# A change to a kernel

A Trainium2 kernel in raw Bass. Each change is traced through the code before it is run; then its result is given, and at the end why.

## The inputs

From the reference program:

~~~python
D_MODEL = 1024
BATCH = 1
SEQ = 2048
DEPTH = 1
DEC_BATCH = 8
DEC_SEQ = 1
PAST_LEN = 4096
PAGE_SIZE = 128
D_MIX = D_MODEL
D_ATT = D_MIX // 2
D_POOL = D_MIX - D_ATT
N_HEADS = 8
V_DIM = D_ATT // N_HEADS
NOPE_DIM = 64
ROPE_DIM = 32
QK_DIM = NOPE_DIM + ROPE_DIM
Q_LORA = 256
KV_LORA = 128
ROPE_BASE = 10000.0
POOL_WINDOWS = (2, 4, 8, 16)
N_POOL_GROUPS = len(POOL_WINDOWS)
POOL_GROUP = D_POOL // N_POOL_GROUPS
POOL_PREV = max(POOL_WINDOWS) - 1
Q_BLOCK = 128
EPS = 1e-6
SM_SCALE = QK_DIM ** -0.5
OFF_Q = 0
OFF_KV = OFF_Q + Q_LORA
OFF_KR = OFF_KV + KV_LORA
OFF_GA = OFF_KR + ROPE_DIM
OFF_U = OFF_GA + D_ATT
OFF_GP = OFF_U + D_POOL
D_IN = OFF_GP + D_POOL
kernel_name = "hymba_mla_pool_decode_step"
_drawn_inputs = setup_inputs
def setup_inputs(seed: int = 0) -> dict:
    key = jax.random.key(seed)
    ks = jax.random.split(key, 32)
    n_pages = PAST_LEN // PAGE_SIZE
    n_pool_pages = (DEC_BATCH * n_pages * 5) // 4
    f32 = jnp.float32
    nrm = lambda k, shp, s=1.0: jax.random.normal(k, shp, f32) * s
    perm = jax.random.permutation(ks[7], n_pool_pages)[: DEC_BATCH * n_pages]
    return {
        "x_prompt": nrm(ks[0], (BATCH, SEQ, D_MODEL)),
        "x_sample": nrm(ks[1], (DEC_BATCH, DEC_SEQ, D_MODEL)),
        "c_prompt": nrm(ks[2], (BATCH, D_MODEL)),
        "c_sample": nrm(ks[3], (DEC_BATCH, D_MODEL)),
        "cache_ckv": nrm(ks[4], (DEPTH, n_pool_pages, PAGE_SIZE, KV_LORA)),
        "cache_krope": nrm(ks[5], (DEPTH, n_pool_pages, PAGE_SIZE, ROPE_DIM)),
        "state_pool": nrm(ks[6], (DEPTH, DEC_BATCH, POOL_PREV, D_POOL)),
        "page_table": perm.reshape(DEC_BATCH, n_pages).astype(jnp.int32),
        "ada_w": nrm(ks[8], (DEPTH, D_MODEL, 3 * D_MODEL), D_MODEL ** -0.5),
        "ada_b": nrm(ks[9], (DEPTH, 3 * D_MODEL), 0.02),
        "norm_w": 1.0 + nrm(ks[10], (DEPTH, D_MODEL), 0.02),
        "w_in": nrm(ks[11], (DEPTH, D_MODEL, D_IN), D_MODEL ** -0.5),
        "q_norm_w": 1.0 + nrm(ks[12], (DEPTH, Q_LORA), 0.02),
        "w_uq": nrm(ks[13], (DEPTH, Q_LORA, N_HEADS, QK_DIM), Q_LORA ** -0.5),
        "kv_norm_w": 1.0 + nrm(ks[14], (DEPTH, KV_LORA), 0.02),
        "w_uk": nrm(ks[15], (DEPTH, KV_LORA, N_HEADS, NOPE_DIM), KV_LORA ** -0.5),
        "w_uv": nrm(ks[16], (DEPTH, KV_LORA, N_HEADS, V_DIM), KV_LORA ** -0.5),
        "w_pool": nrm(ks[17], (DEPTH, N_POOL_GROUPS, POOL_GROUP, POOL_GROUP), POOL_GROUP ** -0.5),
        "b_pool": nrm(ks[18], (DEPTH, N_POOL_GROUPS, POOL_GROUP), 0.01),
        "pool_scale": 1.0 + nrm(ks[19], (DEPTH, D_POOL), 0.05),
        "w_out": nrm(ks[20], (DEPTH, D_MIX, D_MODEL), D_MIX ** -0.5),
        "final_norm_w": 1.0 + nrm(ks[21], (D_MODEL,), 0.02),
    }
def setup_inputs(seed=0):
    import zlib
    import numpy as np
    out = dict(_drawn_inputs(seed))
    spreads = {}
    factors = {'cache_ckv': 7.106,
     'cache_krope': 8.0,
     'norm_w': 3.021,
     'q_norm_w': 8.0,
     'kv_norm_w': 8.075,
     'b_pool': 8.0,
     'pool_scale': 3.213,
     'final_norm_w': 7.661}
    for name, (base, spread) in spreads.items():
        noise = np.random.default_rng([zlib.crc32(name.encode()), seed]).standard_normal(out[name].shape)
        drawn = base * np.exp(spread * noise) if base else spread * noise
        out[name] = __import__('jax').numpy.asarray(drawn.astype(out[name].dtype))
    for name, factor in factors.items():
        out[name] = (out[name] * factor).astype(out[name].dtype)
    return out
~~~

## The kernel

This version passes the check below. Parts that the changes do not touch are left out, as marked.

~~~python
from contextlib import ExitStack
import numpy as np
import concourse.bass as bass
from concourse import mybir
F32 = mybir.dt.float32
F32R = mybir.dt.float32r
BF16 = mybir.dt.bfloat16
I32 = mybir.dt.int32
U32 = mybir.dt.uint32
ALU = mybir.AluOpType
ACT = mybir.ActivationFunctionType
AX = mybir.AxisListType
P = 128
D = 1024
KC = D // P
S = 2048
NB = S // P
DB = 8
NC = DB + 1
H = 8
NOPE, ROPE, VD = 64, 32, 64
QK = NOPE + ROPE
QL, KVL = 256, 128
QC = QL // P
DATT = H * VD
DPOOL = 512
NG = 4
PREV = 15
OFF_KV, OFF_KR, OFF_GA = QL, QL + KVL, QL + KVL + ROPE
DIN = OFF_GA + DATT + 2 * DPOOL
LA = OFF_GA
# ... lines 32 to 35 left out
NPG, PG = 32, 128
QTR = 4
TPP = PG // QTR
MASKED = -1e30
BASE = 16896
GRP = 4
NGRP = NB // GRP
# ... lines 43 to 45 left out
        self.nc, self.at = nc, start
# ... lines 47 to 71 left out
def build(nc, t, o):
# ... lines 73 to 83 left out
    den_d = nc.dram_tensor("den_scratch", (H, S), F32, kind="Internal").ap()
    rden_d = nc.dram_tensor("rden_scratch", (H, S), F32, kind="Internal").ap()
    gate_att_cols = gate_att_d.rearrange("g p s -> p g s")
    keep = Map(nc, BASE)
    ident = keep("ident", [P, P], F32)
# ... lines 89 to 97 left out
    after_keep = keep.at
# ... lines 99 to 102 left out
    with ExitStack() as ctx:
# ... lines 104 to 107 left out
        def sem(name):
            return stage_semaphore(nc, sems, "front_" + name)
# ... lines 110 to 133 left out
        lat_c = m("lat_cols", [P, 3, P], F32)
# ... lines 135 to 182 left out
        tab_in, bw_in = sem("tab_in"), sem("bw_in")
# ... lines 184 to 755 left out
    VW = VD + 1
    tiles = [(I, j) for I in range(NGRP) for j in range(GRP * I + GRP)]
    chunks = [(I, r, c) for I in range(NGRP) for r in range(GRP) for c in range(I + 1)]
    NT, NCH = len(tiles), len(chunks)
    assert NT % 4 == 0 and NCH % 2 == 0
    def tile_cols(k):
        I, j = tiles[k]
# ... lines 763 to 792 left out
    LASTG = NGRP - 1
# ... lines 794 to 802 stand in the diff
    new_col = stay("s_new_col", [P, DB], F32)
    gate = stay("gate", [P, D], F32)
    qabs = stay("s_qabs", [P, DB, H], F32)
    qr = stay("s_qr", [P, DB, GRP, H], F32)
# ... lines 807 to 823 stand in the diff
        nc.alloc_semaphore("out_lo_ready"))
# ... lines 825 to 828 left out
    den_rows = den_d.rearrange("h (i n s) -> h i n s", i=NGRP, s=P)
    rden_rows = rden_d.rearrange("h (i n s) -> h i n s", i=NGRP, s=P)
    LOADS = 5
    def load_cols(eng, raw, gate, rec, cols, landed):
        eng.dma_start(raw[:, 0:NG, :], att_cols[:, :, cols]).then_inc(landed, 16)
        eng.dma_start(raw[:, NG:, :], pool_cols[:, :, cols]).then_inc(landed, 16)
        eng.dma_start(gate[:], gate_att_cols[:, :, cols]).then_inc(landed, 16)
        for k in range(2):
            eng.dma_start(rec[k * VD:(k + 1) * VD], rden_pairs[k, :, cols].partition_broadcast(VD)).then_inc(landed, 16)
# ... lines 838 to 851 left out
    with ExitStack() as ctx:
# ... lines 853 to 856 left out
        def sem(name):
            return stage_semaphore(nc, sems, "att_" + name)
# ... lines 859 to 861 left out
        lat_hi = m("lat_hi", [P, 3, S], F32R)
        v = m("v", [P, NB, H, VW], F32)
        VS = NB * VW + P - VW
        rope = m("rope", [P, S], F32)
        q32 = m("q32", [P, 2, 512], F32)
        rot = m("att_rot", [P, 512], F32)
        wq_raw = m("wq_raw", [P, QC, P], F32)
# ... lines 869 to 882 stand in the diff
        early_map = Map(nc, m.at)
# ... lines 884 to 887 left out
        kr = early_map("kr_rows", [P, NB, ROPE], F32)
        kr_cols = early_map("kr_cols", [P, S], F32)
        tmp = Map(nc, ck_at)
        state_at = tmp.at
        state = tmp("state", [DB, sum((2 << g) - 1 for g in range(NG)), P], F32)
        wuk_t = Map(nc, state_at)("s_wuk_t", [NOPE, H, P], F32)
        wuq_s = tmp("s_wuq", [P, QC, H * QK], F32)
# ... lines 895 to 899 left out
        lat_c = tmp("s_lat_c", [P, 3, DB], F32)
        krt = tmp("s_krt", [ROPE, DB], F32)
        qrow = tmp("s_q", [DB, H, QK], F32)
        qn_c = tmp("s_qn_c", [NOPE, H, DB], F32)
        page_i = tmp("s_page_i", [DB, NPG], I32)
        page_f = tmp("s_page_f", [DB, NPG], F32)
        page_c = tmp("s_page_c", [NPG, DB], F32)
        spread = tmp("s_spread", [NPG, P], F32)
        quarter = tmp("s_quarter", [P, 1], F32)
        pool_c = tmp("s_pool_c", [P, NG, DB], F32)
# ... lines 910 to 917 stand in the diff
        lat_in = [sem(f"lat_in{c}") for c in range(NGRP)]
# ... lines 919 to 923 left out
        q_done, k_done, q_read, q32_ready, q_hi_ready, q_lo_ready, k_hi_ready, k_kept = (
            sem("q_done"), sem("k_done"), sem("q_read"), sem("q32_ready"), sem("q_hi_ready"), sem("q_lo_ready"),
            sem("k_hi_ready"), sem("k_kept"))
        chunk_done, chunk_read, negm_ready, m_turned, m_kept = (
            sem("chunk_done"), sem("chunk_read"), sem("negm_ready"), sem("m_turned"), sem("m_kept"))
        scores_done, exp_done, pv_done = sem("scores_done"), sem("exp_done"), sem("pv_done")
        p_lo_ready = [sem("p_lo_ready0"), sem("p_lo_ready1")]
        vh_hi_ready, vh_ready, ot_ready = sem("vh_hi_ready"), sem("vh_ready"), sem("ot_ready")
        att_out = [sem("att_out0"), sem("att_out1")]
        wuq = t["w_uq"].rearrange("a (c p) h d -> p (a c) h d", p=P)
        wuk = t["w_uk"].rearrange("a k h d -> k (a h) d")
# ... lines 935 to 945 stand in the diff
        setup_pe, setup_dve, pool_pe, pool_dve = sem("setup_pe"), sem("setup_dve"), sem("pool_pe"), sem("pool_dve")
# ... lines 947 to 956 stand in the diff
            return ps_s[:, n % 2, :] if is_first(g) and n % 4 >= 2 else ps_p[:, n % 2, :]
        block = ctx.enter_context(nc.Block())
        @block.sync
        def _(sp):
            def load_weights(g):
                one = ds(g, 1)
                sp.dma_start(wq_raw[:, :, 0:QK].unsqueeze(2), wuq[:, :, one, :]).then_inc(wq_in, 16)
# ... lines 964 to 966 left out
            def store(h, I):
                sp.wait_ge(ot_ready, NGRP * h + I + 1)
                cols = slice(I * 512, (I + 1) * 512)
                sp.dma_start(att_heads[:, ds(h, 1), cols], ot[0:VD, I % 2, :].unsqueeze(1)).then_inc(att_out[I % 2], 16)
                sp.dma_start(den_heads[:, ds(h, 1), cols], ot[VD:VW, I % 2, :].unsqueeze(1)).then_inc(att_out[I % 2], 16)
            def store_last():
                sp.wait_ge(ot_ready, NGRP * H)
                cols = slice(LASTG * 512, S)
# ... lines 975 to 986 stand in the diff
                sp.dma_start(quarter[:], t["c_quarter"]).then_inc(page_in, 16)
                sp.dma_start(z[:], zs_d[0:DB, :]).then_inc(z_in, 16)
                sp.dma_start(qn_w[:, 0:QL], t["q_norm_w"].rearrange("a n -> (a n)").partition_broadcast(DB)).then_inc(s_tab_in, 16)
                sp.dma_start(qn_w[:, QL:], t["kv_norm_w"].rearrange("a n -> (a n)").partition_broadcast(DB)).then_inc(s_tab_in, 16)
                sp.dma_start(tab[:], t["c_rope_sample"].rearrange("t b r -> b t r")).then_inc(s_tab_in, 16)
                at = 0
                for g in range(NG):
                    w = 2 << g
                    sp.dma_start(state[:, at:at + w - 1, :], prev[:, PREV + 1 - w:, g * P:(g + 1) * P]).then_inc(state_in, 16)
                    at += w - 1
                sp.dma_start(wuq_s[:], t["w_uq"].rearrange("a (c p) h d -> p (a c) (h d)", p=P)).then_inc(s_w_in, 16)
                sp.dma_start(wuk_s[:], t["w_uk"].rearrange("a k h d -> (a k) (h d)")).then_inc(s_w_in, 16)
                sp.dma_start(wp_s[:], t["w_pool"].rearrange("a g c d -> c (a g) d")).then_inc(s_w_in, 16)
                sp.dma_start(rows[:, 0, :], t["b_pool"].rearrange("a g c -> (a g c)").partition_broadcast(DB)).then_inc(rows_in, 16)
                sp.dma_start(rows[:, 1, :], t["pool_scale"].rearrange("a c -> (a c)").partition_broadcast(DB)).then_inc(rows_in, 16)
                sp.dma_start(gate[:], gate_d[DB, :].partition_broadcast(P)).then_inc(gate_in, 16)
# ... lines 1003 to 1036 stand in the diff
                cols = slice(c * 512, (c + 1) * 512)
# ... lines 1038 to 1040 left out
                    sp.dma_start(wv_raw[:], t["w_uv"].rearrange("a k h d -> (a k) (h d)")).then_inc(wv_in, 16)
# ... lines 1042 to 1047 stand in the diff
        @block.scalar
        def _(act):
            def prepare(g, slot, c):
                cols = slice(c * 512, (c + 1) * 512)
                act.wait_ge(k_done, NGRP * g + c + 1)
                act.activation(kk[slot][0][0:NOPE, cols], ps_k[0:NOPE, :], ACT.Copy).then_inc(k_hi_ready, 1)
# ... lines 1054 to 1078 left out
            def keep_out(h, I):
# ... lines 1080 to 1082 left out
                act.activation(ot[0:VW, I % 2, :], ps_o[0:VW, I % 2, :], ACT.Copy).then_inc(ot_ready, 1)
            def wo_high(c):
                act.wait_ge(wo_in[c], 16)
                act.activation(wo[0][:, c, :], wo_raw[:, c, :], ACT.Copy).then_inc(wo_hi_ready, 1)
            def first_high():
                act.wait_ge(out_gated, 1)
                act.activation(first_hi[:], first_raw[:], ACT.Copy).then_inc(out_hi_ready, 1)
# ... lines 1090 to 1098 stand in the diff
                    if exists(h + 1, H):
# ... lines 1100 to 1145 left out
        def _(pool):
# ... lines 1147 to 1161 left out
            def values_low(g, slot):
                pool.wait_ge(vh_hi_ready, g + 1)
                hi, lo = (part[:, 0:NB * VW].rearrange("p (n c) -> p n c", c=VW) for part in vh[slot])
                pool.tensor_tensor(lo, v[:, :, ds(g, 1), :].squeeze(2), hi.bitcast(F32), ALU.subtract).then_inc(vh_ready, 1)
            def split(h, k):
                n = tile_cols(k)[1]
                pool.wait_ge(exp_done, NT * h + k + 1)
                pool.tensor_tensor(ph[1][:, k % 4, 0:n], pt[:, k % 2, 0:n], ph[0][:, k % 4, 0:n].bitcast(F32),
# ... lines 1170 to 1176 stand in the diff
                pool.wait_ge(gate_divided, 1)
                pool.tensor_tensor(first_raw[:, 0:NG, :], first_raw[:, 0:NG, :], first_gate[:], ALU.mult).then_inc(out_gated, 1)
            def first_low():
                pool.wait_ge(out_hi_ready, 1)
                pool.tensor_tensor(first_lo[:], first_raw[:], first_hi[:].bitcast(F32), ALU.subtract).then_inc(out_lo_ready, 1)
            def clear():
                pool.wait_ge(q_lo_ready, NGRP * H)
                pool.memset(qr[:], 0.0)
                pool.memset(qa_s[:], 0.0)
# ... lines 1186 to 1211 stand in the diff
                                q_low(h + 1, 1 - e, n)
                        if k == 14:
                            values_low(h + 1, 1 - e)
                    if k == NT // 2 and exists(h + 2, H):
# ... lines 1216 to 1236 left out
        def _(dve):
# ... lines 1238 to 1264 left out
            def split(h, k):
                n = tile_cols(k)[1]
                dve.wait_ge(exp_done, NT * h + k + 1)
                dve.tensor_tensor(ph[1][:, k % 4, 0:n], pt[:, k % 2, 0:n], ph[0][:, k % 4, 0:n].bitcast(F32),
                                  ALU.subtract).then_inc(p_lo_ready[0], 1)
            step = [0]
            def kept(ins):
# ... lines 1272 to 1292 stand in the diff
                    dve.tensor_tensor(s_rot[:, 0, 0:16], z[:, OFF_KR + 16:LA], tab[:, 1, 0:16], ALU.mult)
# ... lines 1294 to 1373 stand in the diff
                    if exists(h + 1, H):
                        for what, n in side[k]:
                            if what == "prepare":
                                prepare(h + 1, 1 - e, n)
                            elif what == "maxima":
# ... lines 1379 to 1392 stand in the diff
                dve.tensor_tensor(lat_lo[:, :, cols], lat_t[:, :, cols], lat_hi[:, :, cols].bitcast(F32),
                                  ALU.subtract).then_inc(lat_lo_ready[0], 1)
# ... lines 1395 to 1405 left out
        def _(pe):
# ... lines 1407 to 1462 left out
            def values(h, e, k):
                I, j = tiles[k]
                c0, n = tile_cols(k)
                pe.wait_ge(exp_done, NT * h + k + 1)
                pe.wait_ge(p_lo_ready[k % 2], NT // 2 * h + k // 2 + 1)
                if k == 0:
                    pe.wait_ge(vh_ready, h + 1)
                if j == 0 and exists(NGRP * h + I - 2, NGRP * H):
                    pe.wait_ge(ot_ready, NGRP * h + I - 1)
# ... lines 1472 to 1539 stand in the diff
                    if exists(h + 1, H):
# ... lines 1541 to 1593 left out
        last = isinstance(s, int) and s == DB - 1
        stride = 1 if last else 2
        items = {j: 1 + stride * j for j in range(CACHED)}
        at = dict(score0=items[ROUNDS[0]], score1=1 + stride * CACHED)
        at.update(prev_total=9 if last else 14, prev_divide=11 if last else 16)
# ... lines 1599 to 1604 left out
    with ExitStack() as ctx:
# ... lines 1606 to 1609 left out
        def sem(name):
            return stage_semaphore(nc, sems, "out_" + name)
        sems += cache_in + [out_r_in0, out_gated, out_hi_ready, out_lo_ready, att_last]
# ... lines 1613 to 1619 stand in the diff
        negm = mo2("s_negm", [1, GRP, QTILE], F32)
        bias = mo2("s_bias", [P, 1], F32)
        dsum = mo2("s_dsum", [P, 2], F32)
        osum = mo2("s_osum", [P, KVL], F32)
        dpick = mo2("s_dpick", [P, H], F32)
        rec = mo2("s_rec", [P, H], F32)
# ... lines 1626 to 1646 left out
        tab_in, gs_in = sem("tab_in"), sem("gs_in")
# ... lines 1648 to 1651 left out
        den_in, rden_ready, rden_out = sem("den_in"), sem("rden_ready"), sem("rden_out")
# ... lines 1653 to 1658 left out
        pv_done, total_ready, summed, rec_ready, olat_ready, ms_zero = (
            sem("pv_done"), sem("total_ready"), sem("summed"), sem("rec_ready"), sem("olat_ready"), sem("ms_zero"))
# ... lines 1661 to 1675 left out
        def _(sp):
# ... lines 1677 to 1689 left out
            sp.dma_start(crow[:].rearrange("p b k -> p (b k)"),
                         o[5].rearrange("a b s k -> (a b s k)").partition_broadcast(P)).then_inc(tab_in, 16)
# ... lines 1692 to 1703 stand in the diff
            sp.wait_ge(y_sum, 3 * NB - 3)
# ... lines 1705 to 1800 left out
        def _(dve):
# ... lines 1802 to 1841 left out
            def divide(s):
                dve.wait_ge(summed, s + 1)
                dve.reciprocal(rec[:], ps_m[:, P + 16:P + 16 + H]).then_inc(rec_ready, 1)
                dve.wait_ge(rec_ready, s + 1)
                dve.tensor_tensor(olat[:, :, ds(s, 1)], ps_m[:, P + 8:P + 8 + H].unsqueeze(2), rec[:].unsqueeze(2),
                                  ALU.mult).then_inc(olat_ready, 1)
            def body(i, e):
                pieces, at = sample_units(i)
# ... lines 1850 to 1855 stand in the diff
                    if v == 3 and exists(n - 1, NB):
# ... lines 1857 to 1873 left out
                    if u == at.get("divide"):
                        divide(i)
                    if u == at.get("mix"):
                        dve.wait_ge(fin_pe, 1)
# ... lines 1878 to 1886 stand in the diff
            split = ps_m[:, 0:KC * DB].rearrange("p (c b) -> p c b", c=KC)
            dve.tensor_copy(ms[0][:, :, 0:DB], split).then_inc(fin_dve, 1)
            dve.wait_ge(fin_dve, 2)
            dve.tensor_tensor(ms[1][:, :, 0:DB], split, ms[0][:, :, 0:DB].bitcast(F32), ALU.subtract).then_inc(fin_dve, 1)
# ... lines 1891 to 1901 left out
        def _(pe):
# ... lines 1903 to 1947 left out
            def spread(s):
# ... lines 1949 to 2019 left out
def _constants():
# ... lines 2021 to 2029 left out
    late = np.where(tok[None, :] <= tok[:, None], 0.0, MASKED)
    windows = 2 ** (np.arange(NG) + 1)
# ... lines 2032 to 2059 left out
~~~

## The check

Each version is built for the chip and then run in the instruction-level simulator with its race detector on. The run must end, and the outputs must be finite and agree with the reference within bounds. A version can fail by a data race, a semaphore race, a deadlock, NaN or inf, wrong values, a read of memory that it has not written, or a refusal by the build. The simulator fills memory that was never written with NaN and refuses most reads of bytes that still belong to an earlier tile.

## Change 1, to the kernel above

~~~diff
--- before.py
+++ after.py
@@ -794,9 +794,6 @@
     LAG = 2
     stay = Map(nc, after_keep)
     wo_hi = stay("wo_hi", [P, KC, D], F32R)
-    wo_at = stay.at
-    wo = [wo_hi, stay("wo_lo", [P, KC, D], F32R)]
-    wo_raw = nc.alloc_sbuf_tensor_at("wo_raw", [P, KC, D], F32, offset=wo_at)
     z = stay("s_z", [DB, DIN], F32)
     mixed = stay("s_mixed", [DB, D], F32)
     pick = stay("s_pick", [P, H], F32)
@@ -807,17 +804,19 @@
     qa_s = stay("s_qabs_now", [P, 2, QTILE], F32)
     qr_s = stay("s_qr_now", [P, 2, GRP, QTILE], F32)
     page_x = stay("s_page_x", [P, DB], U32)
+    first_hi = stay("mixed_hi0", [P, KC, P], F32R)
+    first_lo = stay("mixed_lo0", [P, KC, P], F32R)
+    ck_at = stay.at
+    ck = [stay(f"ck{e}", [P, TPP, KVL], F32) for e in range(2)]
+    cr = [stay(f"cr{e}", [P, TPP, ROPE], F32) for e in range(2)]
+    prepared_at = stay.at
+    even_at = after_keep + (3 * S + 3 * S + NB * H * VW + S + 2 * 512 + 512 + QC * P + VD + 2 * QC * P + 2 * P) * 4
+    stay.at = even_at
+    wo = [wo_hi, stay("wo_lo", [P, KC, D], F32R)]
+    wo_raw = nc.alloc_sbuf_tensor_at("wo_raw", [P, KC, D], F32, offset=even_at)
     first_raw = stay("raw_cols0", [P, KC, P], F32)
     first_gate = stay("gate_cols0", [P, NG, P], F32)
     first_rec = stay("rec_cols0", [P, NG, P], F32)
-    first_hi = stay("mixed_hi0", [P, KC, P], F32R)
-    first_lo = stay("mixed_lo0", [P, KC, P], F32R)
-    prepared_at = stay.at
-    temps_at = after_keep + (3 * S + 3 * S + NB * H * VW + S + 2 * 512 + 512 + QC * P + VD + 2 * QC * P + 2 * P) * 4
-    stay.at = max(stay.at, temps_at)
-    ck_at = stay.at
-    ck = [stay(f"ck{e}", [P, TPP, KVL], F32) for e in range(2)]
-    cr = [stay(f"cr{e}", [P, TPP, ROPE], F32) for e in range(2)]
     cache_in = [nc.alloc_semaphore("cache_in0"), nc.alloc_semaphore("cache_in1")]
     out_r_in0, out_gated, out_hi_ready, out_lo_ready = (
         nc.alloc_semaphore("out_cols_in0"), nc.alloc_semaphore("out_gated"), nc.alloc_semaphore("out_hi_ready"),
@@ -869,14 +868,13 @@
         wk_raw = m("wk_raw", [P, VD], F32)
         wq = [m("wq_hi", [P, QC, P], F32R), m("wq_lo", [P, QC, P], F32R)]
         wk = [m("wk_hi", [P, P], F32R), m("wk_lo", [P, P], F32R)]
-        assert prepared_at <= m.at == temps_at
+        assert prepared_at <= m.at == even_at
         q, kk, vh = [], [], []
         for e in range(2):
             q.append([m(f"q_hi{e}", [P, S], F32R), m(f"q_lo{e}", [P, S], F32R)])
             kk.append([m(f"k_hi{e}", [P, S], F32R), m(f"k_lo{e}", [P, S], F32R)])
             vh.append([m(f"v_hi{e}", [P, VS], F32R), m(f"v_lo{e}", [P, VS], F32R)])
-            if e == 0:
-                temps_end = m.at
+            assert e or stay.at <= m.at
         mx = m("mx", [P, 2, GRP, NGRP], F32)
         negm = m("negm", [P, 2, GRP], F32)
         ot = m("o_cols", [P, 2, 512], F32)
@@ -910,8 +908,8 @@
         s_lat = tmp("s_lat", [DB, LA], F32)
         s_rot = tmp("s_rot", [DB, H, ROPE], F32)
         wsum = tmp("s_wsum", [DB, DPOOL], F32)
-        den = tmp("s_den", [H * GRP, NGRP, P], F32)
-        assert tmp.at <= temps_end
+        den = tmp("s_den", [H * GRP, P], F32)
+        assert tmp.at <= prepared_at
         ps_s, ps_p, ps_o = psum("ps_s", [P, 2, 512]), psum("ps_p", [P, 2, 512]), psum("ps_o", [P, 2, 512])
         ps_q, ps_k = psum("ps_q", [P, 512]), psum("ps_k", [P, 512])
         kr_in, wv_in, rope_in, wq_in = sem("kr_in"), sem("wv_in"), sem("rope_in"), sem("wq_in")
@@ -935,11 +933,10 @@
         att_heads = att_d.rearrange("g (k d) s -> d (g k) s", d=VD)
         den_heads = den_d.rearrange("h (u s) -> u h s", u=1)
         HP = H // 2
-        late_heads = (H - 2, H - 1)
         z_in, s_tab_in, rows_in, s_w_in, state_in, page_in, gate_in = (
             sem("z_in"), sem("s_tab_in"), sem("rows_in"), sem("s_w_in"), sem("state_in"), sem("page_in"), sem("gate_in"))
         wo_in = [sem(f"wo_in{k}") for k in range(KC)]
-        wo_hi_ready, wo_lo_ready = sem("wo_hi_ready"), sem("wo_lo_ready")
+        wo_hi_ready, wo_lo_ready = sem("wo_hi_ready"), [sem("wo_lo_ready0"), sem("wo_lo_ready1")]
         page_turned, page_step, page_ready = sem("page_turned"), sem("page_step"), sem("page_ready")
         den_in, rden_ready, rden_out, gate_divided = sem("den_in"), sem("rden_ready"), sem("rden_out"), sem("gate_divided")
         rot_step, s_lat_ready, zeroed, out_done = sem("rot_step"), sem("s_lat_ready"), sem("zeroed"), sem("out_done")
@@ -947,10 +944,10 @@
         w_out = t["w_out"].rearrange("a (c p) n -> p (a c) n", p=P)
         prev = t["state_pool"].rearrange("a b s c -> (a b) s c")
         u_col = LA + OFF_U
-        WO_HIGH = {(H - 2, 22 + 4 * c): c for c in range(4)}
-        WO_HIGH.update({(H - 1, 4 + 4 * c): 4 + c for c in range(4)})
-        WO_LOW = {(H - 2, 25 + 4 * c): c for c in range(4)}
-        WO_LOW.update({(H - 1, 7 + 4 * c): 4 + c for c in range(4)})
+        WO_HIGH = {6 + 3 * c: c for c in range(KC)}
+        WO_LOW = {8 + 3 * c: c for c in range(KC)}
+        def late(h, k):
+            return (h - (H - 2)) * NT + k if isinstance(h, int) and h >= H - 2 else -1
         def is_first(g):
             return isinstance(g, int) and g == 0
         def chunk_bank(g, n):
@@ -975,12 +972,12 @@
                 sp.dma_start(att_heads[:, H - 1:H, cols], ot[0:VD, LASTG % 2, :].unsqueeze(1)).then_inc(att_last, 16)
                 sp.dma_start(den_heads[:, H - 1:H, cols], ot[VD:VW, LASTG % 2, :].unsqueeze(1)).then_inc(att_last, 16)
             def load_wo():
-                sp.wait_ge(vh_ready, H)
-                sp.wait_ge(k_done, NGRP * H)
+                sp.wait_ge(pv_done, NT * (H - 1))
                 for c in range(KC):
                     sp.dma_start(wo_raw[:, c, :], w_out[:, c, :]).then_inc(wo_in[c], 16)
             def load_setup():
-                sp.wait_ge(pv_done, NT * (H - 1))
+                sp.wait_ge(vh_ready, H)
+                sp.wait_ge(k_done, NGRP * H)
                 sp.wait_ge(q_lo_ready, NGRP * H)
                 sp.dma_start(page_i[:], t["page_table"]).then_inc(page_in, 16)
                 sp.dma_start(spread[:], t["c_spread"]).then_inc(page_in, 16)
@@ -1003,34 +1000,35 @@
                 sp.dma_start(o[7].rearrange("a b s c -> (a b) s c")[:, 0:PREV - 1, :], prev[:, 1:, :]).then_inc(out_done, 16)
                 sp.dma_start(o[7].rearrange("a b s c -> (a b) s c")[:, PREV - 1:, :],
                              zs_d[0:DB, u_col:u_col + DPOOL].unsqueeze(1)).then_inc(out_done, 16)
-            def divide(I):
-                sp.wait_ge(att_out[I % 2], 32 * (2 * (H - 1) + I // 2 + 1))
-                sp.dma_start(den[:, I, :], den_rows[:, I]).then_inc(den_in, 16)
-                sp.wait_ge(rden_ready, I + 1)
-                sp.dma_start(rden_rows[:, I], den[:, I, :]).then_inc(rden_out, 16)
-                sp.wait_ge(rden_out, 16 * (I + 1))
+            def store_latents():
+                sp.wait_ge(s_lat_ready, 1)
+                sp.dma_start(o[5].rearrange("a b s k -> (a b s) k"), s_lat[:, OFF_KV:OFF_KR]).then_inc(out_done, 16)
+                sp.dma_start(o[6].rearrange("a b s k -> (a b s) k"), s_lat[:, OFF_KR:LA]).then_inc(out_done, 16)
+            def divide():
+                sp.wait_ge(att_out[0], 32 * (2 * (H - 1) + 1))
+                sp.dma_start(den[:], den_rows[:, 0]).then_inc(den_in, 16)
+                sp.wait_ge(rden_ready, 1)
+                sp.dma_start(rden_rows[:, 0], den[:]).then_inc(rden_out, 16)
+                sp.wait_ge(rden_out, 16)
             def body(h, e):
                 if exists(h + 2, H):
                     sp.wait_ge(wq_ready, h + 2)
                     load_weights(h + 2)
                 for I in range(NGRP):
-                    if isinstance(h, int) and h == H - 2 and I == 2:
+                    if isinstance(h, int) and h == H - 2:
+                        if I == 2:
+                            load_setup()
+                        if I == LASTG:
+                            store_latents()
+                    if isinstance(h, int) and h == H - 1 and I == 0:
                         load_wo()
-                    if isinstance(h, int) and h == H - 1:
-                        if I == 0:
-                            load_setup()
-                        if I == 2:
-                            sp.wait_ge(s_lat_ready, 1)
-                            sp.dma_start(o[5].rearrange("a b s k -> (a b s) k"), s_lat[:, OFF_KV:OFF_KR]).then_inc(out_done, 16)
-                            sp.dma_start(o[6].rearrange("a b s k -> (a b s) k"), s_lat[:, OFF_KR:LA]).then_inc(out_done, 16)
                     if isinstance(h, int) and h == H - 1 and I == LASTG:
                         store_last()
                     else:
                         store(h, I)
-                    if isinstance(h, int) and h == H - 1 and I < LASTG:
-                        divide(I)
-                        if I == 0:
-                            load_cols(sp, first_raw, first_gate, first_rec, slice(0, P), out_r_in0)
+                    if isinstance(h, int) and h == H - 1 and I == 0:
+                        divide()
+                        load_cols(sp, first_raw, first_gate, first_rec, slice(0, P), out_r_in0)
             load_weights(0)
             sp.dma_start(kr[:], kr_out).then_inc(kr_in, 16)
             for c in range(NGRP):
@@ -1042,6 +1040,7 @@
             sp.wait_ge(wq_ready, 1)
             load_weights(1)
             peeled(sp, HP, lambda i: [body(2 * i + e, e) for e in range(2)])
+            sp.wait_ge(att_out[0], 32 * H * NGRP // 2)
             sp.wait_ge(att_out[1], 32 * (H * NGRP // 2 - 1))
             sp.wait_ge(out_done, 64)
             sp.wait_ge(gate_in, 16)
@@ -1090,9 +1089,9 @@
             def body(h, e):
                 for k in range(NT):
                     exponentials(h, k)
-                    if isinstance(h, int) and (h, k) in WO_HIGH:
-                        wo_high(WO_HIGH[h, k])
-                    if isinstance(h, int) and h == H - 1 and k == 27:
+                    if late(h, k) - NT in WO_HIGH:
+                        wo_high(WO_HIGH[k])
+                    if late(h, k) == NT + 22:
                         first_high()
                     if k == 1:
                         keep_max(h, e, LASTG)
@@ -1170,7 +1169,7 @@
                                    ALU.subtract).then_inc(p_lo_ready[1], 1)
             def wo_low(c):
                 pool.wait_ge(wo_hi_ready, c + 1)
-                pool.tensor_tensor(wo[1][:, c, :], wo_raw[:, c, :], wo[0][:, c, :].bitcast(F32), ALU.subtract).then_inc(wo_lo_ready, 1)
+                pool.tensor_tensor(wo[1][:, c, :], wo_raw[:, c, :], wo[0][:, c, :].bitcast(F32), ALU.subtract).then_inc(wo_lo_ready[0], 1)
             def first_gated():
                 pool.wait_ge(out_r_in0, 16 * LOADS)
                 pool.tensor_tensor(first_gate[:], first_gate[:], first_rec[:], ALU.mult).then_inc(gate_divided, 1)
@@ -1186,26 +1185,25 @@
                 pool.memset(qr_s[:], 0.0)
                 pool.memset(new_col[:], MASKED).then_inc(zeroed, 1)
             def first_gather():
-                pool.wait_ge(setup_dve, 9)
+                pool.wait_ge(setup_dve, 10)
                 pool.wait_ge(pool_dve, 6)
                 pool.wait_ge(out_done, 64)
-                pool.wait_ge(rden_out, 16 * 3)
+                pool.wait_ge(rden_out, 16)
                 gather(pool, 0, 0)
             def body(h, e):
                 for k in range(NT):
                     if k % 2:
                         split(h, k)
-                    if isinstance(h, int) and (h, k) in WO_LOW:
-                        wo_low(WO_LOW[h, k])
-                    if isinstance(h, int) and h == H - 1:
-                        if k == 2:
-                            clear()
-                        if k == 24:
-                            first_gated()
-                        if k == 30:
-                            first_low()
-                        if k == 36:
-                            first_gather()
+                    if late(h, k) - NT in WO_LOW and WO_LOW[k] % 2 == 0:
+                        wo_low(WO_LOW[k])
+                    if late(h, k) == 20:
+                        clear()
+                    if late(h, k) == NT + 19:
+                        first_gated()
+                    if late(h, k) == NT + 25:
+                        first_low()
+                    if late(h, k) == NT + 35:
+                        first_gather()
                     if exists(h + 1, H):
                         for what, n in side[k]:
                             if what == "prepare":
@@ -1272,21 +1270,21 @@
                 step[0] += 1
                 ins.then_inc(setup_dve, 1)
                 return step[0]
-            def pages(k):
-                if k == 6:
+            def wo_low(c):
+                dve.wait_ge(wo_hi_ready, c + 1)
+                dve.tensor_tensor(wo[1][:, c, :], wo_raw[:, c, :], wo[0][:, c, :].bitcast(F32), ALU.subtract).then_inc(wo_lo_ready[1], 1)
+            def pages(n):
+                if n == 23:
                     dve.wait_ge(page_in, 48)
                     dve.tensor_copy(page_f[:], page_i[:]).then_inc(page_step, 1)
-                if k == 9:
+                if n == 25:
                     dve.wait_ge(page_turned, 1)
-                    dve.tensor_copy(page_c[:], ps_k[0:NPG, 0:DB]).then_inc(page_step, 1)
-                if k == 11:
+                    dve.tensor_copy(page_c[:], ps_q[0:NPG, 0:DB]).then_inc(page_step, 1)
+                if n == 27:
                     dve.wait_ge(page_turned, 2)
-                    dve.tensor_scalar(page_x[:], ps_k[:, DB:2 * DB], quarter[:], None, ALU.add).then_inc(page_ready, 1)
-            def divide(I):
-                dve.wait_ge(den_in, 16 * (I + 1))
-                dve.reciprocal(den[:, I, :], den[:, I, :]).then_inc(rden_ready, 1)
-            def latents(k):
-                if k == 7:
+                    dve.tensor_scalar(page_x[:], ps_q[:, DB:2 * DB], quarter[:], None, ALU.add).then_inc(page_ready, 1)
+            def latents(n):
+                if n == 24:
                     dve.wait_ge(z_in, 16)
                     dve.wait_ge(s_tab_in, 48)
                     dve.tensor_tensor(s_lat[:, OFF_KR:LA], z[:, OFF_KR:LA], tab[:, 0, :], ALU.mult)
@@ -1294,80 +1292,87 @@
                     dve.tensor_tensor(s_rot[:, 0, 16:32], z[:, OFF_KR:OFF_KR + 16], tab[:, 1, 16:32], ALU.mult).then_inc(rot_step, 1)
                     dve.wait_ge(rot_step, 1)
                     dve.tensor_tensor(s_lat[:, OFF_KR:LA], s_lat[:, OFF_KR:LA], s_rot[:, 0, :], ALU.add).then_inc(rot_step, 1)
-                if k == 8:
+                if n == 26:
                     dve.scalar_tensor_tensor(out=s_lat[:, 0:QL], in0=z[:, 0:QL], scalar=s_stat[:, 0:1], in1=qn_w[:, 0:QL],
                                              op0=ALU.mult, op1=ALU.mult)
                     dve.wait_ge(rot_step, 2)
                     dve.scalar_tensor_tensor(out=s_lat[:, OFF_KV:OFF_KR], in0=z[:, OFF_KV:OFF_KR], scalar=s_stat[:, 1:2],
                                              in1=qn_w[:, QL:], op0=ALU.mult, op1=ALU.mult).then_inc(s_lat_ready, 1)
-                if k == 12:
+                if n == 29:
                     dve.wait_ge(setup_pe, 1)
                     dve.tensor_copy(lat_c[:], ps_q[:, 0:3 * DB].rearrange("p (c b) -> p c b", c=3))
                     kept(dve.tensor_copy(krt[:], ps_q[0:ROPE, 3 * DB:4 * DB]))
-            def windows(k):
+            def windows(n):
                 u = z[:, u_col:u_col + DPOOL]
-                if k in (10, 12, 13, 14):
-                    g = (10, 12, 13, 14).index(k)
+                part = {28: (0, 0, P), 30: (1, 0, P), 32: (2, 0, P), 34: (3, 0, 64), 36: (3, 64, P)}
+                if n in part:
+                    g, lo, hi = part[n]
                     at = sum((2 << i) - 1 for i in range(g))
                     if g == 0:
                         dve.wait_ge(state_in, 16 * NG)
-                    last = dve.tensor_reduce(wsum[:, g * P:(g + 1) * P], state[:, at:at + (2 << g) - 1, :].rearrange("b s c -> b c s"),
-                                             AX.X, ALU.add)
-                    if g == NG - 1:
+                    last = dve.tensor_reduce(wsum[:, g * P + lo:g * P + hi],
+                                             state[:, at:at + (2 << g) - 1, lo:hi].rearrange("b s c -> b c s"), AX.X, ALU.add)
+                    if hi == P and g == NG - 1:
                         last.then_inc(pool_dve, 1)
-                if k == 15:
+                if n == 38:
                     dve.wait_ge(pool_dve, 1)
                     dve.tensor_tensor(wsum[:], wsum[:], u, ALU.add).then_inc(pool_dve, 1)
+                if n == 40:
                     dve.wait_ge(pool_dve, 2)
                     for g in range(NG):
                         cols = slice(g * P, (g + 1) * P)
                         last = dve.scalar_tensor_tensor(out=wsum[:, cols], in0=wsum[:, cols], scalar=1.0 / (2 << g), in1=u[:, cols],
                                                         op0=ALU.mult, op1=ALU.subtract)
                     last.then_inc(pool_dve, 1)
-                if k == 23:
+                if n == 50:
                     dve.wait_ge(pool_pe, 1)
                     dve.tensor_copy(pool_c[:], ps_p[:, 0, 0:NG * DB].rearrange("p (g b) -> p g b", g=NG)).then_inc(pool_dve, 1)
-                if k == 28:
+                if n == 54:
                     dve.wait_ge(pool_pe, 2)
                     dve.wait_ge(rows_in, 32)
                     dve.tensor_tensor(mixed[:, DATT:], ps_p[0:DB, 0, :], rows[:, 0, :], ALU.add).then_inc(pool_dve, 1)
-                if k == 30:
+                if n == 56:
                     dve.wait_ge(pool_dve, 5)
                     dve.tensor_tensor(mixed[:, DATT:], mixed[:, DATT:], rows[:, 1, :], ALU.mult).then_inc(pool_dve, 1)
-            def sample_queries(k):
-                if k == 16:
-                    dve.wait_ge(setup_pe, 2)
-                    kept(dve.tensor_copy(qrow[:].rearrange("b h d -> b (h d)").rearrange("b (k n) -> b k n", k=2),
-                                         ps_p[0:DB, :, 0:H * QK // 2]))
-                if k == 17:
-                    dve.wait_ge(setup_dve, 2)
+            def sample_queries(n):
+                if n in (31, 33):
+                    i = (n - 31) // 2
+                    dve.wait_ge(setup_pe, 2 + i)
+                    kept(dve.tensor_copy(qrow[:, i * H // 2:(i + 1) * H // 2, :].rearrange("b h d -> b (h d)"),
+                                         ps_q[0:DB, 0:H * QK // 2]))
+                if n == 35:
+                    dve.wait_ge(setup_dve, 3)
                     dve.tensor_tensor(s_rot[:, :, 0:16], qrow[:, :, NOPE + 16:QK],
                                       tab[:, 1, 0:16].unsqueeze(1).broadcast_to([DB, H, 16]), ALU.mult)
                     kept(dve.tensor_tensor(s_rot[:, :, 16:32], qrow[:, :, NOPE:NOPE + 16],
                                            tab[:, 1, 16:32].unsqueeze(1).broadcast_to([DB, H, 16]), ALU.mult))
-                    dve.wait_ge(setup_dve, 3)
+                    dve.wait_ge(setup_dve, 4)
                     kept(dve.tensor_tensor(qrow[:, :, NOPE:QK], qrow[:, :, NOPE:QK],
                                            tab[:, 0, :].unsqueeze(1).broadcast_to([DB, H, ROPE]), ALU.mult))
-                    dve.wait_ge(setup_dve, 4)
+                if n == 37:
+                    dve.wait_ge(setup_dve, 5)
                     kept(dve.tensor_tensor(qrow[:, :, NOPE:QK], qrow[:, :, NOPE:QK], s_rot[:], ALU.add))
-                if k == 20:
-                    dve.wait_ge(setup_pe, 3)
+                if n == 46:
+                    dve.wait_ge(setup_pe, 4)
                     dve.wait_ge(pool_dve, 1)
                     kept(dve.tensor_copy(wuk_t[:].rearrange("p h k -> p (h k)").rearrange("p (a n) -> p a n", a=2), ps_p[0:NOPE]))
-                if k == 24:
-                    dve.wait_ge(setup_pe, 4)
+                if n == 48:
+                    dve.wait_ge(setup_pe, 5)
                     dve.tensor_copy(qn_c[:], ps_k[0:NOPE, 0:H * DB].rearrange("p (h b) -> p h b", h=H))
                     dve.wait_ge(zeroed, 1)
                     for g in range(GRP):
                         last = dve.tensor_copy(qr[g * ROPE:(g + 1) * ROPE, :, g, :],
                                                ps_k[0:ROPE, H * DB:2 * H * DB].rearrange("p (h b) -> p b h", h=H))
                     kept(last)
-                if k == 29:
-                    dve.wait_ge(setup_pe, 5)
+                if n == 53:
+                    dve.wait_ge(setup_pe, 6)
                     kept(dve.tensor_copy(qabs[:], ps_q[:, 0:H * DB].rearrange("p (h b) -> p b h", h=H)))
-                if k == 33:
+                if n == 52:
+                    dve.wait_ge(den_in, 16)
+                    dve.reciprocal(den[:], den[:]).then_inc(rden_ready, 1)
+                if n == 58:
                     dve.tensor_reduce(pick[:], ident[:].rearrange("p (g c) -> p c g", g=GRP)[:, 0:H, :], AX.X, ALU.add)
-                    dve.wait_ge(setup_pe, 6)
+                    dve.wait_ge(setup_pe, 7)
                     kept(dve.tensor_copy(new_col[0:H, :], ps_q[0:H, P:P + DB]))
             def body(h, e):
                 for k in range(NT):
@@ -1379,14 +1384,12 @@
                                 maxima(h + 1, n)
                     if k % 2 == 0:
                         split(h, k)
-                    if isinstance(h, int) and h == H - 1:
-                        pages(k)
-                        latents(k)
-                        windows(k)
-                        sample_queries(k)
-                        for I, at in enumerate((11, 19, 31)):
-                            if k == at:
-                                divide(I)
+                    pages(late(h, k))
+                    latents(late(h, k))
+                    windows(late(h, k))
+                    sample_queries(late(h, k))
+                    if late(h, k) - NT in WO_LOW and WO_LOW[k] % 2:
+                        wo_low(WO_LOW[k])
             for c in range(0, NGRP, 2):
                 cols = slice(c * 512, (c + 1) * 512)
                 dve.wait_ge(lat_hi_ready, c + 1)
@@ -1472,68 +1475,65 @@
                 block = slice(j * VW, j * VW + P)
                 mm3(pe, ps_o[:, I % 2, c0:c0 + n], [part[:, block] for part in vh[e]], [part[:, k % 4, 0:n] for part in ph],
                     j == 0, j == GRP * I + GRP - 1).then_inc(pv_done, 1)
-            def setup(k):
-                if k == 7:
-                    pe.wait_ge(m_kept, NGRP * H)
+            def setup(n):
+                if n == 24:
+                    pe.wait_ge(q_read, NGRP * H)
                     pe.wait_ge(page_step, 1)
-                    pe.transpose(ps_k[0:NPG, 0:DB], page_f[:], ident[0:DB, 0:DB]).then_inc(page_turned, 1)
-                if k == 9:
+                    pe.transpose(ps_q[0:NPG, 0:DB], page_f[:], ident[0:DB, 0:DB]).then_inc(page_turned, 1)
+                if n == 26:
                     pe.wait_ge(page_step, 2)
-                    pe.matmul(ps_k[:, DB:2 * DB], spread[:], page_c[:], start=True, stop=True).then_inc(page_turned, 1)
-                if k == 10:
-                    pe.wait_ge(q_read, NGRP * H)
+                    pe.matmul(ps_q[:, DB:2 * DB], spread[:], page_c[:], start=True, stop=True).then_inc(page_turned, 1)
+                if n == 28:
+                    pe.wait_ge(page_ready, 1)
                     pe.wait_ge(s_lat_ready, 1)
                     for c in range(3):
                         pe.transpose(ps_q[:, c * DB:(c + 1) * DB], s_lat[:, c * P:(c + 1) * P], ident[0:DB, 0:DB])
                     pe.transpose(ps_q[0:ROPE, 3 * DB:4 * DB], s_lat[:, OFF_KR:LA], ident[0:DB, 0:DB]).then_inc(setup_pe, 1)
-                if k in (13, 14):
-                    i = k - 13
+                if n in (30, 32):
+                    i = (n - 30) // 2
                     pe.wait_ge(s_w_in, 48)
-                    pe.wait_ge(setup_dve, 1)
+                    pe.wait_ge(setup_dve, 1 + i)
+                    for c in range(QC):
+                        last = pe.matmul(ps_q[0:DB, 0:H * QK // 2], lat_c[:, c, :],
+                                         wuq_s[:, c, i * H * QK // 2:(i + 1) * H * QK // 2], start=(c == 0), stop=(c == QC - 1))
+                    last.then_inc(setup_pe, 1)
+                if n == 44:
                     pe.wait_ge(chunk_read, NCH * H)
-                    for c in range(QC):
-                        last = pe.matmul(ps_p[0:DB, i, 0:H * QK // 2], lat_c[:, c, :],
-                                         wuq_s[:, c, i * H * QK // 2:(i + 1) * H * QK // 2], start=(c == 0), stop=(c == QC - 1))
-                    if i == 1:
-                        last.then_inc(setup_pe, 1)
-                if k == 18:
-                    pe.wait_ge(setup_dve, 2)
                     for i in range(H):
                         last = pe.transpose(ps_p[0:NOPE, i // 4, (i % 4) * P:(i % 4 + 1) * P], wuk_s[:, i * NOPE:(i + 1) * NOPE], ident[:])
                     last.then_inc(setup_pe, 1)
-                if k == 21:
-                    pe.wait_ge(pool_dve, 3)
+                if n == 46:
                     pe.wait_ge(setup_dve, 6)
-                    for g in range(NG):
-                        last = pe.transpose(ps_p[:, 0, g * DB:(g + 1) * DB], wsum[:, g * P:(g + 1) * P], ident[0:DB, 0:DB])
-                    last.then_inc(pool_pe, 1)
-                if k == 22:
-                    pe.wait_ge(setup_dve, 5)
-                    pe.wait_ge(page_ready, 1)
+                    pe.wait_ge(m_kept, NGRP * H)
                     for i in range(H):
                         pe.transpose(ps_k[0:NOPE, i * DB:(i + 1) * DB], qrow[:, i, 0:NOPE], ident[0:DB, 0:DB])
                         last = pe.transpose(ps_k[0:ROPE, (H + i) * DB:(H + i + 1) * DB], qrow[:, i, NOPE:QK], ident[0:DB, 0:DB])
                     last.then_inc(setup_pe, 1)
-                if k == 26:
+                if n == 48:
+                    pe.wait_ge(pool_dve, 3)
+                    pe.wait_ge(setup_dve, 7)
+                    for g in range(NG):
+                        last = pe.transpose(ps_p[:, 0, g * DB:(g + 1) * DB], wsum[:, g * P:(g + 1) * P], ident[0:DB, 0:DB])
+                    last.then_inc(pool_pe, 1)
+                if n == 51:
+                    pe.wait_ge(setup_dve, 8)
+                    for i in range(H):
+                        last = pe.matmul(ps_q[:, i * DB:(i + 1) * DB], wuk_t[:, i, :], qn_c[:, i, :], start=True, stop=True)
+                    last.then_inc(setup_pe, 1)
+                if n == 52:
                     pe.wait_ge(pool_dve, 4)
                     for g in range(NG):
                         last = pe.matmul(ps_p[0:DB, 0, g * P:(g + 1) * P], pool_c[:, g, :], wp_s[:, g, :], start=True, stop=True)
                     last.then_inc(pool_pe, 1)
-                if k == 27:
-                    pe.wait_ge(setup_dve, 7)
-                    for i in range(H):
-                        last = pe.matmul(ps_q[:, i * DB:(i + 1) * DB], wuk_t[:, i, :], qn_c[:, i, :], start=True, stop=True)
-                    last.then_inc(setup_pe, 1)
-                if k == 31:
-                    pe.wait_ge(setup_dve, 8)
+                if n == 56:
+                    pe.wait_ge(setup_dve, 9)
                     for n in range(DB):
                         pe.matmul(ps_q[0:H, P + n:P + n + 1], qabs[:, n, :], lat_c[:, QC, n:n + 1], start=True, stop=False)
                         last = pe.matmul(ps_q[0:H, P + n:P + n + 1], qr[0:ROPE, n, 0, :], krt[:, n:n + 1], start=False, stop=True)
                     last.then_inc(setup_pe, 1)
             def body(h, e):
                 for k in range(NT):
-                    if isinstance(h, int) and h == H - 1:
-                        setup(k)
+                    setup(late(h, k))
                     scores(h, e, k)
                     if k == 1:
                         turn(h, LASTG)
@@ -1613,7 +1613,7 @@
         mo2 = Map(nc, stay.at)
         wuv_s = mo2("s_wuv", [P, DATT], F32)
         crow = mo2("s_crow", [P, DB, KVL], F32)
-        den = mo2("last_den", [H * GRP, P], F32)
+        den = mo2("late_den", [H * GRP, LASTG, P], F32)
         crt = mo2("crt", [P, 512], F32)
         pr = mo2("pr", [P, NK, 512], F32)
         peak = mo2("s_peak", [P, 2], F32)
@@ -1692,12 +1692,14 @@
             sp.dma_start(wuv_s[:], t["w_uv"].rearrange("a k h d -> (a k) (h d)")).then_inc(tab_in, 16)
             sp.dma_start(fn_w[:], t["final_norm_w"].partition_broadcast(P)).then_inc(tab_in, 16)
             sp.wait_ge(att_last, 32)
-            sp.dma_start(den[:], den_rows[:, LASTG]).then_inc(den_in, 16)
+            for I in range(1, NGRP):
+                sp.dma_start(den[:, I - 1, :], den_rows[:, I]).then_inc(den_in, 16)
             for b in range(2):
                 load_x(b, b)
             sp.wait_ge(rden_ready, 1)
-            sp.dma_start(rden_rows[:, LASTG], den[:]).then_inc(rden_out, 16)
-            sp.wait_ge(rden_out, 16)
+            for I in range(1, NGRP):
+                sp.dma_start(rden_rows[:, I], den[:, I - 1, :]).then_inc(rden_out, 16)
+            sp.wait_ge(rden_out, 16 * LASTG)
             peeled(sp, DB, body)
             sp.wait_ge(lo_ready, NB)
             sp.dma_start(gs, gate_d[0:DB, :]).then_inc(gs_in, 16)
@@ -1850,6 +1852,13 @@
                 for u in range(UNITS):
                     b, v = divmod(u, HU)
                     n = 2 * i + b
+                    if isinstance(i, int) and i == 0 and u in (2, 4, 6):
+                        dve.wait_ge(den_in, 16 * LASTG)
+                        last = dve.reciprocal(den[:, u // 2 - 1, :], den[:, u // 2 - 1, :])
+                        if u == 6:
+                            last.then_inc(rden_ready, 1)
+                    if isinstance(i, int) and i == 0 and u == 16:
+                        dve.wait_ge(tab_in, 48)
                     if v == 1 and exists(n - 1, NB):
                         gate_half(n - 1, 1 - b, 1, P, gate)
                         add_x(n - 1, 1 - b, P)
@@ -1878,9 +1887,6 @@
                         dve.tensor_tensor(mixed[:, 0:DATT], ps_c[0:DB, 0, :], z[:, LA:LA + DATT], ALU.mult).then_inc(fin_dve, 1)
             dve.wait_ge(silu_ready, 1)
             dve.tensor_tensor(mixed[:, DATT:], mixed[:, DATT:], z[:, LA + OFF_GP:DIN], ALU.mult).then_inc(pool_step, 1)
-            dve.wait_ge(den_in, 16)
-            dve.reciprocal(den[:], den[:]).then_inc(rden_ready, 1)
-            dve.wait_ge(tab_in, 48)
             peeled(dve, DB // 2, lambda i: [body(2 * i + e, e) for e in range(2)])
             dve.wait_ge(fin_pe, 2)
             dve.wait_ge(ms_zero, 1)
~~~

### Trace

1. Diff in order.
   - Layout: `wo_lo`, `wo_raw`, `first_raw`, `first_gate`, `first_rec` move to `even_at`. `ck`, `cr` move below it, where `first_hi`, `first_lo` stay.
   - Asserts: `prepared_at <= m.at == even_at`, `assert e or stay.at <= m.at`, `tmp.at <= prepared_at`. `den` shrinks to [32,128].
   - Semaphores and schedule: `wo_lo_ready` becomes a list, and `late(h, k)` counts steps over heads 6 and 7.
   - SP: `load_setup` and `store_latents` run in head 6, `load_wo` in head 7, one `divide`, and a new end wait on `att_out[0]`.
   - ACT and Pool: `WO_HIGH`, `WO_LOW`, `clear`, `first_*` at new steps.
   - DVE: pages go through `ps_q`, queries in two halves, odd `wo_low`.
   - PE: `setup(n)` renumbered.
   - Output stage: `late_den` holds three groups, its reciprocals at u 2, 4, 6, and the `tab_in` wait at u 16.

2. Low space. Offsets are from `after_keep`. `even_at` = 25280·4 = 101120. Low `stay`: wo_hi 32768, z 7808, mixed 4096, pick and new_col 64, gate 4096, qabs 256, qr 1024, page_x 32, first_hi/lo 8192, giving 58336. Add 40·QTILE for `qa_s` and `qr_s`, then ck/cr 40960: 99296 + 40·QTILE. The assert holds for QTILE up to 45. Its value is in a left-out line. The old low part held the same low tensors plus wo_lo 32768 and raw/gate/rec 8192, also 40960, so `prepared_at` has the old value, and the old assert already bounded it by the same sum.

3. Even space. wo_lo 32768 + 4096 + 2048 + 2048 = 40960. Slot 0 is four 8192 tensors plus two of 1103·4 = 4412: 41592. The e = 0 assert holds. `stay.at` ends at `even_at` + 40960, where the old ck/cr ended, so `mo2` starts at the old address. It grows by 1024 B in `late_den`; its total cannot be formed.

4. Temporaries from `ck_at`: state 13312, wuq_s 6144, wuk_s 2048, wp_s 2048, rows 4096, qn_w 1536, tab 256, small ones about 4.4 KiB, s_lat 1664, s_rot 1024, wsum 2048, den 512. That is about 39.1 KB against 40960, with some declarations left out. The sum fits.

5. Is slot 0 free when `wo_raw` lands? NT = 4+8+12+16 = 40. `sp.wait_ge(pv_done, NT * (H - 1))` is 280, every product of heads 0 to 6. Head 7 uses slot 1, and no head 8 is prepared. `first_raw` follows on the same SP stream. `wo_lo` sharing bytes with `wo_raw` is the old in-place subtraction, after `wo_hi_ready` c+1. This write is ordered.

6. Are v, rope, q32, rot and weights dead at `load_setup`? It waits `vh_ready` 8, `k_done` 32, `q_lo_ready` 32: the last value split, key product and query split. The low query split follows the query product and rotation. Ordered.

7. Does `clear` at n = 20 (head 6) overwrite live latents? `new_col` and `qr` fall in `lat_hi`, component 2, used by keys. `clear` waits only `q_lo_ready` 32. ACT `prepare` begins with `act.wait_ge(k_done, NGRP * g + c + 1)`; where the high query copy stands after it is left out. `values_low` at k = 14 precedes on Pool. On the printed lines no unordered pair can be shown. Whether the last `q_low` precedes step 20 depends on left-out `side`; the new times assume it.

8. PE against DVE, head 6. n=24 waits page_step 1 (DVE 23); 26 waits 2 (DVE 25); 28 waits page_ready (27) and s_lat_ready (26); 30 waits setup_dve 1 (29); 32 waits 2 (31). Each producer step is earlier, and DVE step m needs no scores later than m. `ps_q` alternates write, read, write with a wait each time, and starts after `q_read` 32. No bank overlap.

9. Counts, `kept`: n=29→1, 31→2, 33→3, 35→4 and 5, 37→6, 46→7, 48→8, 53→9, 58→10. `setup_pe`: 28→1, 30→2, 32→3, 44→4, 46→5, 51→6, 56→7. DVE waits `2 + i`, 4, 5, 6, 7 match. PE waits 6 at 46, 7 at 48, 8 at 51, 9 at 56 match. `pool_dve`: 36→1, 38→2, 40→3, 50→4, 54→5, 56→6; `pool_pe` 48→1, 52→2. All met from earlier steps.

10. Banks in head 7. `ps_p` is first reused at n=44 after `chunk_read` NCH·8; `ps_k` at n=46 after `m_kept` 32, where the last `turn` is at n=41. `wuk_t` over `state` is written at 46 after pool_dve 1, raised only by the final half of group 3. The n=48 transposes wait for setup_dve 7, the copy out of `ps_p`.

11. Does SP stall the chain? Head 6, I=2: its waits need only head 7's preparation. `store_latents` needs DVE 26. Head 7, I=0: pv_done 280, then the store. `divide` waits `att_out[0]` 32·15 = 480, exactly the slot-0 stores so far. DVE n=52 (k=12) supplies `rden_ready`; group 0's last product is k=3, LAG 2. ACT `wo_high(0)` at k=6 needs only `load_wo`; DVE `wo_low(1)` at k=11 needs ACT k=9. No cycle is visible.

12. First gather, k=35: setup_dve 10, pool_dve 6, out_done 64 (four DMAs) and rden_out 16 cover the PE, DVE and DMA readers of the temporaries. End of block: att_out[0] 32·16 = 512, att_out[1] 32·15 = 480, the last store counting on `att_last`. The removed later divides lose no needed wait.

13. `late` needs integer h: the last peeled trip gives 6 and 7. Before that it is -1, and -41 is in no table. `WO_HIGH[k]` and `WO_LOW[k]` are read only in head 7. No printed wait names `wo_lo_ready`. The reused `n` in the n=56 branch is the last test.

14. Output stage. Columns 0–511 have their reciprocals already; blocks 4 on need groups 1 to 3. Three loads give den_in 48, matching `16 * LASTG`. SP waits rden_ready 1 raised at u=6 and then rden_out 48 before its `body`; x loads 0 and 1 go first. The three reciprocals run in order on VectorE's strict FIFO queue, and the increment is on the last. DVE units 0 to 6 of sample 0 otherwise work on the first gather, already prepared.

15. Is `fn_w` or `crow` read by DVE before u=16? Finishing of block n-1 first exists at b=1, and totals of the previous sample exist only from sample 1. HU and the other units are left out; no early read is shown.

16. Weighing: no fault follows from the printed lines. The open places are Pool's own last `q_low` against step 20, and the moved `tab_in` wait. The riskiest new access is the load of `wo_raw` over slot 0, closed by `sp.wait_ge(pv_done, NT * (H - 1))`; next come the temporaries over v and rope, closed by the three waits of `load_setup`. The forecast is a pass.

Verdict before the run: it passes the check (chance of passing: 77 in 100).

### Result

The version passed the check. It also gave the right result on a Trainium2 chip.

## Why change 1 passed

A near version failed with a semaphore race:

~~~text
SemaphoreRace: Pool (I-12782) clears semaphore 150:att_att_out0 from 512 to 0 but is not ordered after these increments of it, which may then land after it:
  SP (I-5070) (incremented it to 496)
  SP (I-5071) (incremented it to 512)
~~~

From that version to this one:

~~~diff
--- before.py
+++ after.py
@@ -1041,4 +1041,5 @@
             load_weights(1)
             peeled(sp, HP, lambda i: [body(2 * i + e, e) for e in range(2)])
+            sp.wait_ge(att_out[0], 32 * H * NGRP // 2)
             sp.wait_ge(att_out[1], 32 * (H * NGRP // 2 - 1))
             sp.wait_ge(out_done, 64)
~~~

The easiest break was the end-of-block count on `att_out[0]`. Each store raises it by 32, and groups 0 and 2 use it: 2 stores × 8 heads × 32 = 512. Before the change, SP's `divide(2)` in the last head waited for 32·(14+1+1) = 512. The single `divide()` now waits only for `32 * (2 * (H - 1) + 1)` = 480, before head 7's group 2 store. Nothing else printed waits for that store's two DMAs. The added `sp.wait_ge(att_out[0], 32 * H * NGRP // 2)` = 512 restores the order before the stage's semaphores are cleared. `att_out[1]` needs only 480, since the last store counts on `att_last`.

The near version lacked only this line. Its message names the clear from 512 to 0 and SP's increments to 496 and 512, which are the two DMAs of that last slot-0 store. The deciding rule is the message's: a clear must be ordered after every earlier increment. The Trainium skill adds that a DMA's data has landed only at the full increment of 16, so issuing the store does not order the clear after its increments.

The relocated buffers have the guards that their new places need: `sp.wait_ge(pv_done, NT * (H - 1))` = 280 before `wo_raw` lands on slot 0, and the three waits at the head of `load_setup`. The near version was not run on a chip; this one gave the right result there.

The trace in hindsight. The forecast was right. Step 12 counted the new end wait as 512 and `att_out[1]` as 480, which closes the race. Its words "The removed later divides lose no needed wait" are false: the removed `divide(2)` held the only printed wait for `att_out[0]` at 512, and the near version raced without a replacement. Step 7 says "`new_col` and `qr` fall in `lat_hi`"; by the trace's own sizes `qr` spans 49088 to 50112, while two latent tensors end at 49152, so 960 of its 1024 bytes lie in `v`. Step 7 also rested on the left-out `side`, the start of the map and the place of the high query copy; steps 14 and 15 rested on left-out units. The pass settles those doubts for the simulator, and the chip run gave right values.

To carry over. When a change removes a step that waits for a DMA's semaphore, recount that semaphore's final value and check that some remaining wait reaches it before the stage's semaphores are cleared.
